# A change to a kernel

A Trainium2 kernel in Tile. Each change is traced through the code before it is run; then its result is given, and at the end why.

## The inputs

From the reference program:

~~~python
D_MODEL = 1024
BATCH = 1
SEQ = 2048
DEPTH = 1
BRANCH_WIDTH = D_MODEL // 2
N_BRANCH = 3
LN_EPS = 1e-5
RW_HEAD_DIM = 64
RW_HEADS = BRANCH_WIDTH // RW_HEAD_DIM
RW_DECAY_RANK = 64
RW_ICLR_RANK = 64
RW_GN_EPS = 64e-5
M2_HEAD_DIM = 64
M2_HEADS = BRANCH_WIDTH // M2_HEAD_DIM
M2_GROUPS = 2
M2_STATE = 128
M2_CONV = 4
M2_CHUNK = 128
M2_EPS = 1e-5
GLA_HEADS = 4
GLA_KEY_DIM = BRANCH_WIDTH // 2
GLA_VAL_DIM = BRANCH_WIDTH
GLA_GATE_RANK = 16
GLA_GATE_TAU = 16.0
GLA_CHUNK = 64
GLA_EPS = 1e-5
DEEPNORM_ALPHA = (2.0 * DEPTH) ** 0.25
DEEPNORM_BETA = (8.0 * DEPTH) ** -0.25
RW_SHIFT_WIDTH = 3 * BRANCH_WIDTH + RW_DECAY_RANK + RW_ICLR_RANK
M2_XBC_WIDTH = BRANCH_WIDTH + 2 * M2_GROUPS * M2_STATE
IN_SIZES = (RW_SHIFT_WIDTH, BRANCH_WIDTH,
            M2_XBC_WIDTH, M2_HEADS, BRANCH_WIDTH,
            GLA_KEY_DIM, GLA_KEY_DIM, GLA_VAL_DIM, GLA_GATE_RANK, BRANCH_WIDTH,
            N_BRANCH * D_MODEL)
IN_WIDTH = sum(IN_SIZES)
~~~

The reference program's inputs, by name, type and shape:

~~~text
x: float32 [1, 2048, 1024]
c: float32 [1, 1024]
ada_w: float32 [1, 1024, 3072]
ada_b: float32 [1, 3072]
w_in: float32 [1, 1024, 8344]
rw_mu: float32 [1, 1664]
rw_w0: float32 [1, 512]
rw_w_up: float32 [1, 64, 512]
rw_a0: float32 [1, 512]
rw_a_up: float32 [1, 64, 512]
rw_k_k: float32 [1, 512]
rw_k_a: float32 [1, 512]
rw_r_k: float32 [1, 8, 64]
rw_ln_g: float32 [1, 512]
rw_ln_b: float32 [1, 512]
m2_conv_w: float32 [1, 4, 1024]
m2_conv_b: float32 [1, 1024]
m2_dt_bias: float32 [1, 8]
m2_a_log: float32 [1, 8]
m2_d_skip: float32 [1, 8]
m2_norm_w: float32 [1, 512]
gla_gk_up: float32 [1, 16, 256]
gla_gk_b: float32 [1, 256]
gla_norm_w: float32 [1, 128]
w_branch: float32 [1, 3, 512, 1024]
w_out: float32 [1, 1024, 1024]
post_g: float32 [1, 1024]
post_b: float32 [1, 1024]
~~~

## The kernel

This version passes the check below. Parts that the changes do not touch are left out, as marked.

~~~python
from contextlib import contextmanager
import numpy as np
import concourse.bass as bass
from concourse import mybir
F32 = mybir.dt.float32
F32R = mybir.dt.float32r
U32 = mybir.dt.uint32
AF = mybir.ActivationFunctionType
ALU = mybir.AluOpType
AX = mybir.AxisListType
PSUM = bass.MemoryType.PSUM
P = 128
SEQ = 2048
D = 1024
T = 512
NQ = SEQ // T
KD = D // P
ALPHA = 2.0 ** 0.25
CH = 64
NCH = T // CH
NU = 4
RW_C = float(np.exp(-0.5))
_V = {}
# ... lines 24 to 29 left out
NVEC = _n
_C = {}
_n = 0
for _name, _cnt in (("ident", P), ("gmask", P), ("causal", P), ("bones", P), ("one", 1),
                    ("eps5", 1), ("epsgn", 1), ("epskk", 1), ("expkk", 1), ("m24", 1),
                    ("scan64", T), ("scan128", T), ("ones", P)):
    _C[_name] = _n
    _n += _cnt
NCON = _n
def consts():
    a = np.zeros((P, NCON), np.float32)
    def put(name, v):
        v = np.asarray(v, np.float32)
        a[:, _C[name]:_C[name] + v.shape[1]] = v
# ... lines 44 to 47 left out
    put("causal", i[:, None] <= i[None, :])
    put("bones", i[:, None] // 64 == i[None, :] // 64)
    put("one", np.ones((P, 1)))
    put("ones", np.ones((P, P)))
    t = np.arange(T)
    put("scan64", np.broadcast_to(t % CH != 0, (P, T)))
# ... lines 54 to 63 left out
SBUF_TAGS = {
    "wr": (K2, 4), "wh": (K2, 4), "wl": (K2, 4), "hTh": (K2, KD), "hTl": (K2, KD),
    "ar": (K4, 4), "bk": (K4, 4), "A": (K4, 8), "Tt": (K4, 2), "iN": (K4, 1), "iU": (K4, 1), "ld": (K4, 1),
    "v": (K2, 4), "k": (K2, 2), "y": (K2, 2), "G": (520, 1),
    "r": (K2, 1), "d": (K2, 1), "GI": (K2, 1), "ta": (K2, 1), "sq": (K2, 1), "kn": (K2, 1), "th": (K2, 1),
    "wm": (K2, 1), "sgo": (K2, 1), "p2": (K2, 1), "iX": (256, 1), "ysq": (K2, 1),
    "cA": (K2, 1), "cB": (K2, 1), "wn": (K2, 1), "SV": (K2, 2), "bt": (256, 2), "st": (K2, 2), "hs": (128, 8),
    "up": (K2, 2), "gu": (256, 1), "rs": (K2, 1),
}
PSUM_TAGS = {"mm": 2, "pA": 1, "pB": 1, "pC": 1, "pD": 2, "pE": 1}
DECAY, SOON, LATE, NEXT, STATS, TILE = 100, -100, 300, 80, 40, 40
BEFORE, GAP = 8, 6
def sb(g, tag, shape, dt=F32):
    n, bufs = SBUF_TAGS[tag]
    size = 1
    for x in shape[1:]:
        size *= x
    assert size <= n, (tag, shape)
    t = g.sp.tile([P, n], dt, name=tag, tag=tag, bufs=bufs)[0:shape[0], 0:size]
    if len(shape) == 3:
        t = t.rearrange("p (a b) -> p a b", a=shape[1])
    elif len(shape) == 4:
        t = t.rearrange("p (a b c) -> p a b c", a=shape[1], b=shape[2])
    return t
def small(g, tag, shape, bufs=2):
    return g.sp.tile(list(shape), F32, name=tag, tag=tag, bufs=bufs)
def pt(g, tag, shape=(P, T)):
    t = g.pp.tile([P, T], F32, name=tag, tag=tag, bufs=PSUM_TAGS[tag])
    size = 1
    for x in shape[1:]:
        size *= x
    t = t[0:shape[0], 0:size]
    if len(shape) == 3:
        t = t.rearrange("p (a b) -> p a b", a=shape[1])
    elif len(shape) == 4:
        t = t.rearrange("p (a b c) -> p a b c", a=shape[1], b=shape[2])
    return t
@contextmanager
def later(g, n):
    with g.tc.high_priority(-n):
        yield
TILES = {}
_cols = []
def _tile(key, first):
    TILES[key] = len(_cols)
    _cols.append(first)
# ... lines 110 to 126 left out
NTILE = len(_cols)
GV = 4232
PAIR = [(3200, 8, 0), (4744, 16, 32)]
def build(tc, A, out, dbg=None, nq=NQ):
    nc = tc.nc
    g = Ctx()
    g.tc, g.nc, g.A, g.nq = tc, nc, A, nq
    dbg = dbg or {}
    dram = tc.dram_tile
    g.y_dram = [dbg[f"y{b}"] if f"y{b}" in dbg else dram([512, SEQ], F32, name=f"yd{b}") for b in range(3)]
    g.acs_dram = dram([NQ, 8, T], F32, name="acsd")
    g.gate_dram = dram([1, D], F32, name="gated")
    g.gates_dram = dram([NQ, 24, P, T], F32, name="gatesd")
    with tc.tile_pool(name="base", bufs=1) as base, tc.tile_pool(name="sp", bufs=1) as sp, \
            tc.tile_pool(name="pp", bufs=1, space=PSUM) as pp:
        g.base, g.sp, g.pp = base, sp, pp
        vec = base.tile([P, NVEC], F32, name="vec")
        nc.sync.dma_start(vec, A["vec"])
        cs = base.tile([P, _C["scan64"]], F32, name="cs")
        nc.sync.dma_start(cs, A["con"][:, :_C["scan64"]])
        g.scan = [base.tile([P, T], F32, name=f"scan{n}") for n in (64, 128)]
        g.vec = vec
        g.v = lambda name, i=0: vec[:, _V[name] + i:_V[name] + i + 1]
        g.c = lambda name, n=1: cs[:, _C[name]:_C[name] + n]
        g.ident = g.c("ident", P)
        g.cmask = base.tile([P, P], U32, name="cmask")
        nc.vector.tensor_scalar(g.cmask, g.c("causal", P), 0.5, None, ALU.is_gt)
        g.ones = base.tile([P, P], F32R, name="onesr")
        ones = sb(g, "th", [P, P])
        nc.sync.dma_start(ones, A["con"][:, _C["ones"]:_C["ones"] + P])
        nc.scalar.copy(g.ones, ones)
        g.csil = base.tile([P, KD], F32, name="csil")
        srcs = []
        g.planned, g.gated = [0] * NQ, [0] * NQ
        for q in range(nq):
            srcs += m_weights(g, q) + r_weights(g, q)
        srcs += o_weights(g, nq)
        g.W = Weights(g, srcs, 3)
        xn = norm_x(g, 0)
        ada_begin(g)
        m = m_begin(g)
        for q in range(nq):
            m.hT = [], []
            for k in range(KD):
                if q == 0 and k % 2 == 0:
                    ada(g, k // 2)
                split_h(g, m, h[k] if q else norm_h(g, xn, k))
                gla_values(g, m, k, ("pA", "pB", "pC", "pE") if q else ("pB", "pC", "pD", "pD"))
            mamba_gla(g, m, q)
            if q == 0:
                r = r_begin(g, nq)
            r.hT = m.hT
            fill = Fill(g, r, q, ("r", "end"))
            rwkv(g, r, q, fill)
            if q + 1 < nq:
                xn, h = norm_x(g, q + 1), []
                for k in range(KD):
                    with later(g, TILE // 2 * k):
                        h.append(norm_h(g, xn, k))
            fill.rest()
        phase_o(g, out, nq)
def ada_tile(g, k, n, tag):
    w = sb(g, tag, [P, D])
    g.nc.sync.dma_start(w, g.A["ada_w"].rearrange("(k p) n -> k p n", p=P)[k][:, n * D:(n + 1) * D])
    return w
def ada_sum(g, k, w, acc):
    c = g.csil[:, k:k + 1]
    if k == 0:
        g.nc.vector.tensor_scalar(acc, w, c, None, ALU.mult)
    else:
        g.nc.vector.scalar_tensor_tensor(acc, w, c, acc, ALU.mult, ALU.add)
def ada_begin(g):
    nc = g.nc
    cv = g.vec[:, _V["c"]:_V["c"] + KD]
    th = sb(g, "p2", [P, KD])
    nc.scalar.activation(th, cv, AF.Tanh, scale=0.5)
    nc.vector.scalar_tensor_tensor(g.csil, th, 1.0, cv, ALU.add, ALU.mult)
    nc.vector.tensor_scalar(g.csil, g.csil, 0.5, None, ALU.mult)
    g.shift, g.scale1 = [], []
def ada(g, b):
# ... lines 207 to 209 left out
    N = 256
    row, acc = pt(g, "mm", [1, N]), sb(g, "ar", [P, N])
    for h in range(2):
        w = []
        for i, tag in enumerate(("A", "bk")):
            t = sb(g, tag, [P, KD // 2, N])
            nc.sync.dma_start(t, src[h][:, :, i * D + b * N:i * D + (b + 1) * N])
# ... lines 217 to 221 left out
    line = sb(g, "bt", [1, N])
    nc.scalar.copy(line, row)
    col = pt(g, "mm", [P, 2, 2])
    for i in range(2):
        nc.tensor.matmul(col[:, 0, i:i + 1], line[:, i * P:(i + 1) * P], g.c("one")[0:1], start=True, stop=True)
        nc.tensor.matmul(col[:, 1, i:i + 1], acc[:, i * P:(i + 1) * P], g.c("one"), start=True, stop=True)
    shift, scale1 = (g.base.tile([P, 2], F32, name=f"{n}{b}") for n in ("shift", "scale"))
    nc.vector.tensor_tensor(shift, col[:, 0], ab[:, 2 * b:2 * b + 2], ALU.add)
# ... lines 230 to 232 left out
def ada_gate(g):
# ... lines 234 to 236 left out
        ada_sum(g, k, ada_tile(g, k, 2, "A"), acc)
    gb = sb(g, "ld", [1, D])
    nc.sync.dma_start(gb, g.A["adabg"][None, :])
    for n in range(2):
        ns = slice(n * 512, (n + 1) * 512)
        ps = pt(g, "pB", [1, 512])
        nc.tensor.matmul(ps, g.c("one"), acc[:, ns], start=True, stop=True)
        nc.vector.scalar_tensor_tensor(gb[:, ns], ps, 1.0, gb[:, ns], ALU.add, ALU.add)
    nc.sync.dma_start(g.gate_dram, gb)
class Weights:
    def __init__(self, g, srcs, ahead):
        self.g, self.ahead = g, ahead
        self.srcs = [s[:, i:i + 512] for s in srcs for i in range(0, s.shape[1], 512)]
        self.packed = [s is g.A["w_pair"] for s in srcs for i in range(0, s.shape[1], 512)]
        self.i = 0
        self.ready = []
    def _fetch(self):
# ... lines 254 to 256 left out
        if self.packed[self.i - 1]:
            raw = sb(g, "wr", [P, KD, 64])
            nc.sync.dma_start(raw, src.rearrange("p (k n) -> p k n", k=KD))
            hi, lo = sb(g, "wh", [P, 4, P], F32R), sb(g, "wl", [P, 4, P], F32R)
            for i, t in enumerate((hi, lo)):
                split2(g, raw[:, 4 * i:4 * i + 4], t[:, :, 0:64], t[:, :, 64:128])
        else:
            hi, lo = sb(g, "wh", [P, 512], F32R), sb(g, "wl", [P, 512], F32R)
            load_split(g, src, hi, lo, "wr")
        self.ready.append((hi, lo))
    def fetch(self):
        while self.i < len(self.srcs) and len(self.ready) <= self.ahead:
            self._fetch()
    def next(self):
        self.fetch()
        return self.ready.pop(0)
def wtile(g, key):
    if key == "dtgk":
        return g.A["w_pair"]
    return g.A["w_gv"][key[1]] if key[0] == "gv" else g.A["w_in"][TILES[key]]
def proj(g, ps, hT):
    nc = g.nc
    hh, hl = hT
    for k in range(KD):
        if k % 4 == 0:
            wh, wl = g.W.next()
        a, b = (w[:, k % 4 * P:(k % 4 + 1) * P] for w in (wh, wl))
        nc.tensor.matmul(ps, a, hh[k], start=k == 0, stop=False)
        nc.tensor.matmul(ps, a, hl[k], start=False, stop=False)
        nc.tensor.matmul(ps, b, hh[k], start=False, stop=k == KD - 1)
def proj_pair(g, ps, hT):
    hh, hl = hT
    w = g.W.next()
    for k in range(KD):
        a = w[k // 4][:, k % 4]
        g.nc.tensor.matmul(ps, a, hh[k], start=k == 0, stop=False)
        g.nc.tensor.matmul(ps, a, hl[k], start=False, stop=k == KD - 1)
def split2(g, src, hi, lo):
    g.nc.scalar.copy(hi, src)
    g.nc.vector.tensor_tensor(lo, src, hi, ALU.subtract)
def colsum(g, ps, x, tags, start, stop):
    hi, lo = (sb(g, tag, [P, T], F32R) for tag in tags)
    split2(g, x, hi, lo)
    with later(g, TILE):
        g.nc.tensor.matmul(ps, g.ones, hi, start=start, stop=False)
        g.nc.tensor.matmul(ps, g.ones, lo, start=False, stop=stop)
def load_split(g, src, hi, lo, stage):
    raw = sb(g, stage, [P, src.shape[1]])
    g.nc.sync.dma_start(raw, src)
    split2(g, raw, hi, lo)
def norm_x(g, q):
    nc = g.nc
    xn = [sb(g, "A", [P, D]) for _ in range(T // P)]
    mv, rs = small(g, "omv", [P, 4, 2]), small(g, "ors", [P, 4])
    st = small(g, "ost", [P, 4, 2, 6], 1)
    for tb, x in enumerate(xn):
        nc.sync.dma_start(x, g.A["x"][q * T + tb * P:q * T + (tb + 1) * P, :])
        for i in range(2):
            nc.vector.bn_stats(st[:, tb, i], x[:, i * 512:(i + 1) * 512])
        nc.vector.bn_aggr(mv[:, tb], st[:, tb])
    nc.scalar.activation(rs, mv[:, :, 1], AF.Ln, bias=g.c("eps5"))
    nc.scalar.activation(rs, rs, AF.Exp, scale=-0.5)
    for tb, x in enumerate(xn):
        nc.vector.tensor_scalar(x, x, mv[:, tb, 0:1], rs[:, tb:tb + 1], ALU.subtract, ALU.mult)
    return xn
def norm_h(g, xn, k):
    nc = g.nc
    p = pt(g, ("pA", "pE")[k % 2])
    for tb in range(T // P):
        nc.tensor.transpose(p[:, tb * P:(tb + 1) * P], xn[tb][:, k * P:(k + 1) * P], g.ident)
    h = sb(g, KEYS[k], [P, T])
    nc.scalar.activation(h, p, AF.Identity, scale=g.scale1[k // 2][:, k % 2:k % 2 + 1],
                         bias=g.shift[k // 2][:, k % 2:k % 2 + 1])
    return h
def split_h(g, m, h):
    a, b = sb(g, "hTh", [P, T], F32R), sb(g, "hTl", [P, T], F32R)
    split2(g, h, a, b)
    m.hT[0].append(a)
    m.hT[1].append(b)
def mproj(g, hT):
    ps = pt(g, "mm")
    proj(g, ps, hT)
    return ps
def m_weights(g, q):
    keys = [("gv", k) for k in range(KD)] + ["dtgk"]
    keys += [("xbc", n) for n in (0, 1, 4, 6)]
    keys += [("z", 0), ("z", 1)]
    keys += [("xbc", n) for n in (2, 3, 5, 7)] + [("z", 2), ("z", 3)]
    keys += gate_keys(g, q, ("m", "g"))
    for hp in range(2):
        keys += [("gg", 2 * hp), ("gg", 2 * hp + 1)]
        for n in "qk":
            keys += gate_keys(g, q, ("m", n + str(hp))) + [("g" + n, hp)]
        keys += gate_keys(g, q, ("m", "e" + str(hp)))
    return [wtile(g, key) for key in keys]
def m_begin(g):
    nc, base = g.nc, g.base
    m = Ctx()
    m.cw = base.tile([P, 40], F32, name="cwh")
    nc.vector.tensor_scalar(m.cw, g.vec[:, _V["cw"]:_V["cw"] + 40], 0.5, None, ALU.mult)
    m.nw = base.tile([P, 5], F32, name="nwh")
    nc.vector.tensor_scalar(m.nw[:, 0:4], g.vec[:, _V["m2nw"]:_V["m2nw"] + 4], 0.5, None, ALU.mult)
    nc.vector.tensor_scalar(m.nw[:, 4:5], g.v("glanw"), 0.5, None, ALU.mult)
    m.gkup = sb(g, "gu", [48, 256])
    nc.sync.dma_start(m.gkup[32:48], g.A["gk_up"])
    m.ahead = base.tile([8, 1], F32, name="ahead")
    nc.scalar.activation(m.ahead, g.v("alog")[0:8], AF.Exp)
    nc.vector.tensor_scalar(m.ahead, m.ahead, -1.0, None, ALU.mult)
    m.halo = base.tile([P, 8, 3], F32, name="halo")
    nc.vector.memset(m.halo, 0.0)
    nc.sync.dma_start(g.scan[1], g.A["con"][:, _C["scan128"]:_C["scan128"] + T])
    m.state = [None, None]
    m.stbuf = [sb(g, "st", [P, 2, 4, 64]) for _ in range(2)]
    m.gstate = [None, None]
    return m
def mamba_gla(g, m, q):
    nc = g.nc
    m.att = []
    for i in range(2):
        a = sb(g, "A", [P, 4, P])
        nc.gpsimd.memset(a, 0.0)
        m.att.append(a)
    ps = pt(g, "mm")
    proj_pair(g, ps, m.hT)
    m.gkd, dt, x = sb(g, "wm", [48, T]), sb(g, "d", [8, T]), sb(g, "ysq", [48, T])
    nc.scalar.copy(x, ps[64:112])
    nc.vector.tensor_tensor(m.gkd[32:48], ps[32:48], x[32:48], ALU.add)
    nc.vector.scalar_tensor_tensor(dt, ps[0:8], g.v("dtb")[0:8], x[0:8], ALU.add, ALU.add)
    with later(g, DECAY):
        m_decays(g, m, q, dt)
    xs0 = sb(g, "bk", [P, 2, T])
    bc0 = sb(g, "ar", [P, 2, T])
    for n, o in ((0, xs0[:, 0]), (1, xs0[:, 1]), (4, bc0[:, 0]), (6, bc0[:, 1])):
        conv(g, m, n, o)
    if q == 0:
        ada_gate(g)
    mamba_group(g, m, q, 0, xs0, bc0)
    xs1 = sb(g, "bk", [P, 2, T])
    bc1 = sb(g, "ar", [P, 2, T])
    for n, o in ((2, xs1[:, 0]), (3, xs1[:, 1]), (5, bc1[:, 0]), (7, bc1[:, 1])):
        conv(g, m, n, o)
    mamba_group(g, m, q, 1, xs1, bc1)
    gates_ahead(g, m, q, ("m", "g"))
    for hp in range(2):
        gla(g, m, q, hp)
def m_decays(g, m, q, dt):
    nc = g.nc
    e, u, ln = (sb(g, tag, [8, T]) for tag in ("GI", "ta", "kn"))
    nc.scalar.activation(e, dt, AF.Abs)
    nc.scalar.activation(e, e, AF.Exp, scale=-1.0)
    nc.vector.tensor_scalar(u, e, 1.0, None, ALU.add)
    nc.scalar.activation(ln, u, AF.Ln)
    nc.vector.scalar_tensor_tensor(u, u, -1.0, e, ALU.add, ALU.subtract)
    nc.scalar.activation(e, ln, AF.Exp, scale=-1.0)
    nc.vector.tensor_tensor(u, u, e, ALU.mult)
    nc.vector.tensor_tensor(ln, ln, u, ALU.subtract)
    nc.vector.scalar_tensor_tensor(dt, dt, 0.0, ln, ALU.max, ALU.add)
    nc.vector.tensor_scalar(u, dt, m.ahead, None, ALU.mult)
    acs = sb(g, "ysq", [8, T])
    nc.vector.tensor_tensor_scan(acs, g.scan[1][0:8], u, 0.0, ALU.mult, ALU.add)
    nc.sync.dma_start(g.acs_dram[q], acs)
    p = pt(g, "pD", [P, 4, 2, 8])
    for b in range(4):
        nc.tensor.transpose(p[:, b, 0], dt[:, b * P:(b + 1) * P], g.ident[0:8, 0:8])
        nc.tensor.transpose(p[:, b, 1], acs[:, b * P:(b + 1) * P], g.ident[0:8, 0:8])
    m.tok = small(g, "tok", [P, 4, 2, 8])
    nc.vector.tensor_copy(m.tok, p)
def conv(g, m, i, o):
    nc = g.nc
    ps = mproj(g, m.hT)
    R = sb(g, "G", [P, T + 3])
    with later(g, SOON):
        nc.scalar.copy(R[:, 3:], ps)
        nc.scalar.activation(o, ps, AF.Identity, scale=m.cw[:, 24 + i:25 + i], bias=m.cw[:, 32 + i:33 + i])
    nc.vector.tensor_copy(R[:, 0:3], m.halo[:, i])
    nc.vector.tensor_copy(m.halo[:, i], R[:, T:T + 3])
    for j in range(3):
        nc.vector.scalar_tensor_tensor(o, R[:, j:j + T], m.cw[:, j * 8 + i:j * 8 + i + 1], o,
                                       ALU.mult, ALU.add)
    th = sb(g, "th", [P, T])
    nc.scalar.activation(th, o, AF.Tanh)
    nc.vector.scalar_tensor_tensor(o, th, 1.0, o, ALU.add, ALU.mult)
def silu2(g, m, o):
    ps = mproj(g, m.hT)
    th = sb(g, "th", [P, T])
    with later(g, SOON):
        g.nc.scalar.activation(th, ps, AF.Tanh, scale=0.5)
        g.nc.vector.scalar_tensor_tensor(o, th, 1.0, ps, ALU.add, ALU.mult)
def mamba_group(g, m, q, gr, xs, bc):
    nc = g.nc
# ... lines 447 to 460 left out
    for b in range(4):
# ... lines 462 to 473 left out
        nc.tensor.transpose(p1[:, 2 * P:3 * P], Bc[:, bs], g.ident)
        nc.tensor.matmul(p1[:, 3 * P:4 * P], Bc[:, bs], Cc[:, bs], start=True, stop=True)
        sv = sb(g, "SV", [P, 2, 4, 64])
        xdt, xe = sv[:, 0], sv[:, 1]
        nc.vector.tensor_tensor(xdt, p1[:, 0:256].rearrange("p (h x) -> p h x", h=4),
                                tdt[:, b, :, None].to_broadcast([P, 4, 64]), ALU.mult)
        bcb = sb(g, "iX", [P, 2, P])
        Bt, cbm = bcb[:, 0], bcb[:, 1]
        nc.scalar.copy(Bt, p1[:, 256:384])
        nc.vector.tensor_tensor(cbm, p1[:, 384:512], g.c("causal", P), ALU.mult)
        nc.vector.tensor_tensor(xe, xdt, de[:, :, None].to_broadcast([P, 4, 64]), ALU.mult)
# ... lines 485 to 489 left out
        st = m.state[gr]
        p2 = pt(g, "pD", [P, 2, 2, P])
        for h in range(4):
            nc.tensor.matmul(p2[64 * (h % 2):64 * (h % 2) + 64, 0, h // 2], xdt[:, h], att[:, h],
                             start=True, stop=True)
        if st is not None:
            for i in range(2):
                nc.tensor.matmul(p2[:, 1, i], st[:, i * P:(i + 1) * P], Cc[:, bs], start=True, stop=True)
            yo = sb(g, "bt", [P, 2, P])
            nc.vector.tensor_tensor(yo, p2[:, 1], ea[:, :, bs], ALU.mult)
            nc.vector.tensor_tensor(y[:, :, bs], p2[:, 0], yo, ALU.add)
        else:
            nc.scalar.copy(y[:, :, bs], p2[:, 0])
        p3 = pt(g, "pD", [P, 256])
        nc.tensor.matmul(p3, Bt, xe.rearrange("p h x -> p (h x)"), start=True, stop=True)
        ns = m.stbuf[gr][:, b % 2]
        nf = ns.rearrange("p h x -> p (h x)")
        if st is not None:
            nc.vector.tensor_tensor(ns, st.rearrange("p (h x) -> p h x", h=4),
                                    cd[:, :, None].to_broadcast([P, 4, 64]), ALU.mult)
            nc.vector.tensor_tensor(nf, nf, p3, ALU.add)
        else:
            nc.scalar.copy(nf, p3)
        m.state[gr] = nf
    pm = pt(g, "pD")
    for i in range(2):
        ti = 2 * gr + i
        nc.vector.scalar_tensor_tensor(y[:, i], xs[:, i], g.v("dskip", ti), y[:, i], ALU.mult, ALU.add)
        nc.vector.tensor_tensor(y[:, i], y[:, i], zg[:, i], ALU.mult)
        sq = sb(g, "sq", [P, T])
        nc.scalar.activation(sq, y[:, i], AF.Square)
        colsum(g, pm, sq, ("cB", "p2"), i == 0, i == 1)
    iv = sq
    nc.scalar.activation(iv, pm, AF.Ln, scale=0.25 / 256, bias=g.c("eps5"))
    nc.scalar.activation(iv, iv, AF.Exp, scale=-0.5)
    for i in range(2):
        ti = 2 * gr + i
        nc.vector.scalar_tensor_tensor(y[:, i], y[:, i], m.nw[:, ti:ti + 1], iv, ALU.mult, ALU.mult)
        nc.sync.dma_start(g.y_dram[1][ti * P:(ti + 1) * P, q * T:(q + 1) * T], y[:, i])
def gla_values(g, m, k, banks):
    nc = g.nc
    if k == 0:
        m.pv, m.vt = [pt(g, tag) for tag in banks], []
    wh, wl = g.W.next()
    for b, p in enumerate(m.pv):
        a, l = (h[k][:, b * P:(b + 1) * P] for h in m.hT)
        nc.tensor.matmul(p, a, wh, start=k == 0, stop=False)
        nc.tensor.matmul(p, a, wl, start=False, stop=False)
        nc.tensor.matmul(p, l, wh, start=False, stop=k == KD - 1)
    if k == KD - 1:
        for b, p in enumerate(m.pv):
            m.vt.append(sb(g, "v", [P, 4, P]))
            (nc.vector.tensor_copy if b % 2 else nc.scalar.copy)(m.vt[b].rearrange("p h x -> p (h x)"), p)
def gla(g, m, q, hp):
    nc = g.nc
    tau = 1.0 / 16.0
    f = lambda t: t.rearrange("p b l -> p (b l)")
    pg = pt(g, "pB")
    nc.tensor.matmul(pg, m.gkup[32:48, hp * P:(hp + 1) * P], m.gkd[32:48], start=True, stop=True)
    gb = g.v("gkb", hp)
    d1, d2, cs, E1 = (sb(g, tag, [P, 4, P]) for tag in ("d", "GI", "ta", "kn"))
    nc.scalar.activation(f(d1), pg, AF.Abs, bias=gb)
    nc.scalar.activation(d1, d1, AF.Exp, scale=-1.0)
    nc.scalar.activation(d1, d1, AF.Ln, bias=1.0)
    nc.vector.tensor_scalar(f(d2), pg, gb, 0.0, ALU.add, ALU.min)
    nc.vector.tensor_tensor(d2, d2, d1, ALU.subtract)
    nc.vector.tensor_tensor_scan(f(cs), g.scan[1], f(d2), 0.0, ALU.mult, ALU.add)
    nc.vector.tensor_tensor(d1, cs, cs[:, :, 63:64].to_broadcast([P, 4, P]), ALU.subtract)
    nc.vector.tensor_tensor(d2, cs, cs[:, :, 127:128].to_broadcast([P, 4, P]), ALU.subtract)
    nc.scalar.activation(E1, d1, AF.Exp, scale=tau)
    nc.scalar.activation(d1, d1, AF.Exp, scale=-tau)
    nc.scalar.activation(d2, d2, AF.Exp, scale=-tau)
    nc.scalar.activation(cs, cs, AF.Exp, scale=tau)
    dec = small(g, "gdec", [P, 4])
    nc.vector.tensor_copy(dec, cs[:, :, 127])
    sg = sb(g, "bk", [P, 2, T])
    for j in range(2):
        silu2(g, m, sg[:, j])
    gates_ahead(g, m, q, ("m", "q" + str(hp)))
    pq = mproj(g, m.hT)
    qg, qt = sb(g, "r", [P, T]), sb(g, "sgo", [P, T])
    with later(g, SOON):
        nc.vector.scalar_tensor_tensor(qg, pq, 0.125, f(cs), ALU.mult, ALU.mult)
        nc.vector.scalar_tensor_tensor(qt, pq, 0.125, f(E1), ALU.mult, ALU.mult)
    gates_ahead(g, m, q, ("m", "k" + str(hp)))
    pk = mproj(g, m.hT)
    gates_ahead(g, m, q, ("m", "e" + str(hp)))
    kt, ke = sb(g, "p2", [P, T]), sb(g, "iU", [P, T])
    with later(g, SOON):
        nc.vector.tensor_tensor(kt, pk, f(d1), ALU.mult)
        nc.vector.tensor_tensor(ke, pk, f(d2), ALU.mult)
    pk = pt(g, "pC", [P, 4, P])
    for b in range(4):
        nc.tensor.transpose(pk[:, b], ke[:, b * P:(b + 1) * P], g.ident)
    ket = sb(g, "cB", [P, 4, P])
    nc.scalar.copy(ket, pk)
    pa = [pt(g, tag, [P, 4, P]) for tag in ("pB", "pC")]
    for b in range(4):
        bs = slice(b * P, (b + 1) * P)
        for j in range(2):
            js = slice(64 * j, 64 * j + 64)
            nc.tensor.matmul(pa[j][:, b], kt[js, bs], qt[js, bs], start=True, stop=True)
    for j in range(2):
        nc.vector.copy_predicated(m.att[j], g.cmask[:, None, :].to_broadcast([P, 4, P]), pa[j])
    S = []
    cur = m.gstate[hp]
    pS = pt(g, "pE", [P, 4, P])
    for b in range(4):
        for j in range(2):
            nc.tensor.matmul(pS[64 * j:64 * j + 64, b], ket[:, b, 64 * j:64 * j + 64], m.vt[b][:, hp * 2 + j],
                             start=True, stop=True)
    for b in range(4):
        S.append(cur)
        ns = sb(g, "hs", [P, P])
        if cur is None:
            nc.scalar.copy(ns, pS[:, b])
        else:
            nc.vector.scalar_tensor_tensor(ns, cur, dec[:, b:b + 1], pS[:, b], ALU.mult, ALU.add)
        cur = ns
    m.gstate[hp] = cur
    pos = [pt(g, tag, [P, 4, P]) for tag in ("pB", "pC")]
    for j in range(2):
        for b in range(4):
            nc.tensor.matmul(pos[j][:, b], m.vt[b][:, hp * 2 + j], m.att[j][:, b], start=b == 0, stop=S[b] is None,
                             skip_group_check=True)
    for b in range(4):
        for j in range(2):
            js = slice(64 * j, 64 * j + 64)
            if S[b] is not None:
                nc.tensor.matmul(pos[j][:, b], S[b][js], qg[js, b * P:(b + 1) * P], start=False, stop=True,
                                 skip_group_check=True)
    os, iv = [], sb(g, "Tt", [P, 2, T])
    for j in range(2):
        po = pos[j]
        nc.scalar.activation(iv[:, j], f(po), AF.Square)
        o = sb(g, "y", [P, T])
        nc.vector.scalar_tensor_tensor(o, f(po), m.nw[:, 4:5], sg[:, j], ALU.mult, ALU.mult)
        pm = pt(g, ("pA", "pE")[j])
        colsum(g, pm, iv[:, j], (("SV", "p2"), ("th", "wn"))[j], True, True)
        os.append((o, pm))
    with later(g, TILE):
        for j, (o, pm) in enumerate(os):
            nc.scalar.activation(iv[:, j], pm, AF.Ln, scale=1.0 / P, bias=g.c("eps5"))
        nc.scalar.activation(iv, iv, AF.Exp, scale=-0.5)
        for j, (o, pm) in enumerate(os):
            h = hp * 2 + j
            nc.vector.tensor_tensor(o, o, iv[:, j], ALU.mult)
            nc.sync.dma_start(g.y_dram[2][h * P:(h + 1) * P, q * T:(q + 1) * T], o)
BORDER = (1, 2, 0)
HALF = 4
GATES = [(b, i) for i0 in range(0, KD, HALF) for b in BORDER for i in range(i0, i0 + HALF)]
AHEAD = {("r", "r0"): 1, ("r", "r1"): 1, ("r", "r2"): 1, ("r", "r3"): 1, ("r", "end"): 18, ("m", "e0"): 2}
def gate_keys(g, q, point):
    n = AHEAD.get(point, 0)
    at = g.planned[q]
    g.planned[q] += n
    return [("lg", b * 8 + i) for b, i in GATES[at:at + n]]
def gate_steps(g, m, q, n):
    nc = g.nc
    hh, hl = m.hT
    for _ in range(n):
        ps = pt(g, "mm")
        for k in range(KD):
            if k % 4 == 0:
                wh, wl = g.W.next()
            a, b = (w[:, k % 4 * P:(k % 4 + 1) * P] for w in (wh, wl))
            for i, (w, h) in enumerate(((a, hh), (a, hl), (b, hh))):
                nc.tensor.matmul(ps, w, h[k], start=k == 0 and i == 0, stop=k == KD - 1 and i == 2)
                yield
        t = sb(g, "th", [P, T])
        with later(g, SOON):
            nc.scalar.activation(t, ps, AF.Tanh, scale=0.5)
        nc.sync.dma_start(g.gates_dram[q, g.gated[q]], t)
        g.gated[q] += 1
def gates_ahead(g, m, q, point):
    for _ in gate_steps(g, m, q, AHEAD.get(point, 0)):
        pass
class Fill:
    def __init__(self, g, m, q, point):
        self.steps = gate_steps(g, m, q, AHEAD[point])
    def __call__(self, n):
        for _ in range(n):
            next(self.steps, None)
    def rest(self):
        for _ in self.steps:
            pass
def r_weights(g, q):
    keys = ["wdad"] + [("k", hp) for hp in range(NU)]
    for pts in ((("r", "r"),), (("v", "v"), ("g", "rg"))):
        for hp in range(NU):
            for point, key in pts:
                keys += gate_keys(g, q, ("r", point + str(hp))) + [(key, hp)]
    keys += gate_keys(g, q, ("r", "end"))
    return [wtile(g, key) for key in keys]
def r_begin(g, nq):
    nc, base = g.nc, g.base
    m = Ctx()
    v = g.vec
    nc.sync.dma_start(g.scan[0], g.A["con"][:, _C["scan64"]:_C["scan64"] + T])
    m.up = sb(g, "up", [P, 512], F32R), sb(g, "up", [P, 512], F32R)
    load_split(g, g.A["rw_up"], *m.up, "ysq")
    def vop(name, n, out, mul, add):
        t = base.tile([P, n], F32, name=out)
        nc.vector.tensor_scalar(t, v[:, _V[name]:_V[name] + n], mul, add, ALU.mult, ALU.add)
        return t
# ... lines 695 to 702 left out
    m.prev = base.tile([P, 13], F32, name="prev")
# ... lines 704 to 711 left out
def rwkv(g, m, q, fill):
    nc = g.nc
    wm = rw_mix(g, m, 12, "ysq")
    nc.scalar.activation(wm[0:64], wm[0:64], AF.Tanh)
    m.wm = sb(g, "wm", [P, T], F32R), sb(g, "wn", [P, T], F32R)
    split2(g, wm, *m.wm)
    sq = [sb(g, tag, [P, 2, T]) for tag in ("iN", "iU")]
    one = lambda i: sq[i // 2][:, i % 2]
    ks = []
    for i in range(NU):
# ... lines 722 to 724 left out
        if i == 2:
            rw_inverse_root(g, sq[0])
    hps = []
    for i, k in enumerate(ks):
        hps.append(rw_keys(g, m, q, i, (k, one(i)), str(i)))
        if i:
            rw_within(g, hps[i - 1])
        else:
            rw_length(g, one(3))
            rw_inverse_root(g, sq[1])
    rw_within(g, hps[-1])
    rw_inverse(g, m, q, hps)
    for i, h in enumerate(hps):
        rw_values(g, m, q, i, h, str(i))
    fill(BEFORE * 3 * KD)
    rw_merge(g, m, hps, fill)
    rw_norm(g, m, q, rw_chain(g, m, q, hps, fill))
def rw_mix(g, m, i, tag):
    nc = g.nc
    ps = mproj(g, m.hT)
    o = sb(g, tag, [P, T])
    mu = g.v("mu", i)
    with later(g, SOON):
        nc.scalar.activation(o, ps, AF.Copy, scale=m.mu1[:, i:i + 1])
        nc.vector.scalar_tensor_tensor(o[:, 1:T], ps[:, 0:T - 1], mu, o[:, 1:T], ALU.mult, ALU.add)
        nc.vector.scalar_tensor_tensor(o[:, 0:1], m.prev[:, i:i + 1], mu, o[:, 0:1], ALU.mult, ALU.add)
        nc.vector.tensor_copy(m.prev[:, i:i + 1], ps[:, T - 1:T])
    return o
def rw_raw_key(g, m, hp, sq):
    k = rw_mix(g, m, 4 + hp, ("k", "k", "y", "y")[hp])
    g.nc.scalar.activation(sq, k, AF.Square, scale=g.v("k_k", hp))
    return k
def rw_length(g, sq):
    pn = pt(g, "pD")
    g.nc.tensor.matmul(pn, g.c("bones", P), sq, start=True, stop=True)
    g.nc.scalar.activation(sq, pn, AF.Relu, bias=g.c("m24"))
def rw_inverse_root(g, sq):
    g.nc.scalar.activation(sq, sq, AF.Ln, scale=65536.0, bias=g.c("epskk"))
    g.nc.scalar.activation(sq, sq, AF.Exp, scale=-0.5, bias=g.c("expkk"))
def rw_keys(g, m, q, hp, ks, at):
    nc = g.nc
    h = Ctx()
    k, inv = ks
    cb = lambda t: t.rearrange("p (c t) -> p c t", c=NCH)
    col = lambda t: t[:, hp:hp + 1]
    pw, pa = pt(g, "pD"), pt(g, "pD")
    for n, (a, b) in enumerate(((0, 0), (0, 1), (1, 0))):
        for o, js in ((pw, slice(0, 64)), (pa, slice(64, 128))):
            nc.tensor.matmul(o, m.up[a][js, hp * P:(hp + 1) * P], m.wm[b][js], start=n == 0, stop=n == 2)
    cs = sb(g, "d", [P, T])
    nc.scalar.activation(cs, pw, AF.Tanh, scale=0.5, bias=col(m.w0h))
    nc.vector.tensor_scalar(cs, cs, 1.0, None, ALU.add)
    nc.vector.tensor_tensor_scan(cs, g.scan[0], cs, 0.0, ALU.mult, ALU.add)
    G = sb(g, "G", [P, NCH, CH + 1])
    nc.gpsimd.memset(G[:, :, 0:1], 1.0)
    nc.scalar.activation(G[:, :, 1:], cb(cs), AF.Exp, scale=-0.5 * RW_C)
    GI = sb(g, "GI", [P, T])
    nc.scalar.activation(GI, cs, AF.Exp, scale=0.5 * RW_C)
    h.gc = small(g, "gc", [P, NCH], 4)
    nc.vector.tensor_copy(h.gc, G[:, :, CH])
    ta = sb(g, "ta", [P, T])
    nc.scalar.activation(ta, pa, AF.Tanh, scale=0.5, bias=col(m.a0h))
# ... lines 787 to 793 left out
    nc.vector.tensor_scalar(ta, ta, col(m.kah), col(m.kab), ALU.mult, ALU.add)
    nc.vector.tensor_tensor(k, k, ta, ALU.mult)
    nc.vector.tensor_tensor(h.bk[:, :, 1], cb(k), cb(GI), ALU.mult)
    gates_ahead(g, m, q, ("r", "r" + at))
    r = rw_mix(g, m, hp, "r")
    nc.vector.tensor_tensor(h.ar[:, :, 1], cb(r), G[:, :, 1:], ALU.mult)
    nc.vector.scalar_tensor_tensor(k, r, col(m.rkh), k, ALU.mult, ALU.mult)
    h.rk = k
    return h
def rw_within(g, h):
    nc = g.nc
    h.A = [sb(g, "A", [P, NCH, P]) for _ in range(2)]
    p = [[pt(g, tag, [P, 4, P]) for tag in tags] for tags in (("pA", "pB"), ("pC", "pE"))]
    for c in range(NCH):
        for j in range(2):
            js = slice(64 * j, 64 * j + 64)
            nc.tensor.matmul(p[c // 4][j][:, c % 4], h.bk[js, c].rearrange("p x t -> p (x t)"),
                             h.ar[js, c].rearrange("p x t -> p (x t)"), start=True, stop=True)
    for i in range(2):
        for j in range(2):
            nc.vector.tensor_tensor(h.A[j][:, 4 * i:4 * i + 4], p[i][j],
                                    g.c("gmask", P)[:, None, :].to_broadcast([P, 4, P]), ALU.mult)
def rw_values(g, m, q, hp, h, at):
    nc = g.nc
    gates_ahead(g, m, q, ("r", "v" + at))
    h.v = rw_mix(g, m, 8 + hp, "v")
    pb = pt(g, "pA")
    nc.tensor.matmul(pb, g.c("bones", P), h.rk, start=True, stop=True)
    p2 = sb(g, "p2", [P, T])
    nc.vector.tensor_tensor(p2, pb, h.v, ALU.mult)
    gates_ahead(g, m, q, ("r", "g" + at))
    pg = mproj(g, m.hT)
    th = sb(g, "th", [P, T])
    nc.scalar.activation(th, pg, AF.Tanh, scale=0.5)
    sg = sb(g, "sgo", [P, T])
    nc.vector.scalar_tensor_tensor(sg, th, 1.0, pg, ALU.add, ALU.mult)
    nc.vector.scalar_tensor_tensor(p2, p2, m.lnb[:, hp:hp + 1], sg, ALU.add, ALU.mult)
    nc.sync.dma_start(m.sd[q * NU + hp, 0], sg)
    nc.sync.dma_start(m.sd[q * NU + hp, 1], p2)
def rw_inverse(g, m, ui, hps):
    nc = g.nc
    NH = 2 * NU
    nl = NH * NCH * 2
    view = lambda d: d[ui].rearrange("(b h c) (r t) -> r h c b t", h=NH, c=NCH, b=2, r=32)
    ud, td = view(m.ud), view(m.td)
    N = sb(g, "iN", [nl, 32, 32])
    for i, h in enumerate(hps):
        for j in range(2):
            hd = 2 * i + j
            nc.sync.dma_start(m.nd[ui, hd], h.A[j][0:64])
            for b in range(2):
                ln = (b * NH + hd) * NCH
                rows = slice(32 * b, 32 * b + 32)
                nc.sync.dma_start(N[ln:ln + NCH], m.nd[ui, hd, rows, :, rows].rearrange("r c t -> c r t"))
    U = sb(g, "iU", [nl, 32, 32])
# ... lines 849 to 857 left out
    V = sb(g, "iN", [nl, 32, 32])
# ... lines 859 to 869 left out
def rw_merge(g, m, hps, fill):
    nc = g.nc
    X = []
    for n in range(NU // 2):
# ... lines 874 to 876 left out
        for i in range(2):
            for c in range(NCH):
                for j in range(2):
                    nc.tensor.matmul(px[64 * j + 32:64 * j + 64, i, c], hps[2 * n + i].A[j][0:32, c, 32:64],
                                     T11[:, (2 * i + j) * NCH + c], start=True, stop=True)
        X.append(sb(g, ("kn", "d")[n], [P, 2, NCH, 32]))
        for j in range(2):
            rs = slice(64 * j + 32, 64 * j + 64)
            (nc.vector.tensor_copy if j else nc.scalar.copy)(X[n][rs], px[rs])
        fill(GAP)
    for n, Tt in enumerate(m.Tt):
        p = pt(g, ("pA", "pB")[n], [P, 2, NCH, 32])
        for i in range(2):
            for c in range(NCH):
                for j in range(2):
                    rs = slice(64 * j + 32, 64 * j + 64)
                    nc.tensor.matmul(p[64 * j:64 * j + 32, i, c], X[n][rs, i, c], Tt[rs, i, c, 32:64],
                                     start=True, stop=True)
        for j in range(2):
            rs = slice(64 * j, 64 * j + 32)
            (nc.vector.tensor_copy if j else nc.scalar.copy)(Tt[rs, :, :, 32:64], p[rs])
        fill(GAP)
def rw_chain(g, m, q, hps, fill):
    nc = g.nc
    S = m.state
    gc = small(g, "gcu", [P, NU, NCH])
    for i, h in enumerate(hps):
        nc.gpsimd.tensor_copy(gc[:, i], h.gc)
    pairs = [(i, h, j, slice(64 * j, 64 * j + 64)) for i, h in enumerate(hps) for j in range(2)]
    Tt = lambda i, js, c: m.Tt[i // 2][js, i % 2, c]
    SV, bt, P1, bank, ys = {}, {}, {}, {}, []
    def turn(c):
        if c % 2 == 0:
            pv = pt(g, "pD", [P, NU, P])
            for i, h in enumerate(hps):
                nc.tensor.transpose(pv[:, i], h.v[:, c * CH:(c + 2) * CH], g.ident)
            sv = sb(g, ("iN", "iU")[c // 2 % 2], [P, 2, NU, P])
            nc.scalar.copy(sv[64:128, 0], pv[0:64])
            nc.scalar.copy(sv[64:128, 1], pv[64:128])
            SV[c], SV[c + 1] = sv[:, 0], sv[:, 1]
        pb = pt(g, "pD", [P, NU, P])
        for i, h in enumerate(hps):
            nc.tensor.transpose(pb[:, i], h.bk[:, c].rearrange("p x t -> p (x t)"), g.ident)
        bt[c] = sb(g, "SV", [P, NU, P])
        nc.scalar.copy(bt[c], pb)
    def stateless(c):
        bank[c] = pt(g, ("pA", "pB")[c % 2], [P, 2, NU, CH])
        for i, h, j, js in pairs:
            nc.tensor.matmul(bank[c][js, 0, i], h.A[j][64:128, c, 0:64], SV[c][64:128, i, js],
                             start=i == 0, stop=True, skip_group_check=True)
        P1[c] = sb(g, "bt", [P, NU, CH])
        nc.scalar.copy(P1[c], bank[c][:, 0])
    turn(0)
    fill(GAP)
    stateless(0)
    for c in range(NCH):
# ... lines 933 to 936 left out
        if c % 2 == 0:
            y, py = sb(g, ("y", "y", "cA", "cB")[c // 2], [P, NU, P]), pt(g, "pE", [P, 2, NU, CH])
            ys.append(y)
        if S is not None:
            for i, h, j, js in pairs:
                nc.tensor.matmul(now[js, 0, i], h.ar[js, c, 0], S[js, i], start=i == 0, stop=True,
                                 skip_group_check=True)
            for i, h, j, js in pairs:
                nc.tensor.matmul(py[js, c % 2, i], h.ar[js, c, 1], S[js, i], start=i == 0 and c % 2 == 0,
                                 stop=False, skip_group_check=True)
            nc.vector.tensor_tensor(P1[c], now[:, 0], P1[c], ALU.add)
            fill(GAP)
        pu = bank[c][:, 1]
        for i, h, j, js in pairs:
            nc.tensor.matmul(pu[js, i], Tt(i, js, c), P1[c][js, i], start=False, stop=True, skip_group_check=True)
        for j in range(2):
            js = slice(64 * j, 64 * j + 64)
            (nc.vector.tensor_copy if j else nc.scalar.copy)(SV[c][0:64, :, js], pu[js])
        if c + 1 < NCH:
            stateless(c + 1)
        fill(GAP)
        for i, h, j, js in pairs:
            nc.tensor.matmul(now[js, 1, i], bt[c][:, i, js], SV[c][:, i, js], start=i == 0 and S is None,
                             stop=True, skip_group_check=True)
        for i, h, j, js in pairs:
            nc.tensor.matmul(py[js, c % 2, i], h.A[j][:, c, 64:128], SV[c][:, i, js],
                             start=i == 0 and S is None, stop=True, skip_group_check=True)
        if c % 2:
            for j in range(2):
                for n in range(2):
                    nc.scalar.copy(y[64 * n:64 * n + 64, :, 64 * j:64 * j + 64], py[64 * j:64 * j + 64, n])
        Sn = m.stbuf[:, c % 2]
        gb = gc[:, :, c:c + 1].to_broadcast([P, NU, CH])
        if S is None:
            nc.vector.tensor_tensor(Sn, now[:, 1], gb, ALU.mult)
        else:
            nc.vector.tensor_tensor(Sn, now[:, 1], S, ALU.add)
            nc.vector.tensor_tensor(Sn, Sn, gb, ALU.mult)
        S = Sn
    m.state = S
    return ys
def rw_norm(g, m, q, ys):
# ... lines 979 to 982 left out
    wide = lambda a: a[:, :, None].to_broadcast([P, ng, CH])
    for n, y in enumerate(ys):
        y8 = groups(y)
        nc.vector.reduce_sum(st[:, 0, n], y8, axis=AX.X)
        nc.vector.scalar_tensor_tensor(y8, wide(st[:, 0, n]), -1.0 / 64, y8, ALU.mult, ALU.add)
        sq = sb(g, "ysq", [P, ng, CH])
        nc.scalar.activation(sq, y8, AF.Square)
        nc.vector.reduce_sum(st[:, 1, n], sq, axis=AX.X)
# ... lines 991 to 1002 left out
        o = sb(g, ("ysq", "p2")[n % 2], [P, NU, P])
# ... lines 1004 to 1007 left out
KEYS = ("d", "GI", "ta", "kn", "r", "sq", "G", "sgo")
STAGE = ("SV", "wn", "SV", "rs")
def o_weights(g, nq):
    srcs = []
    for q in range(nq):
        assert g.planned[q] == len(GATES)
        srcs += [g.A["w_branch"][b * 8 + i] for b, i in GATES]
        for n in range(2):
            if n == 0 or q < nq - 1:
                srcs += [g.A["w_out"][n, k] for k in range(KD // 2)]
    return srcs
# ... lines 1019 to 1024 left out
                t = sb(g, "A", [P, 2, T], F32R)
# ... lines 1026 to 1096 left out
            def column(tb, k, w1, w2):
                mh, ml = (mg[k][:, i, tb * P:(tb + 1) * P] for i in range(2))
                nc.tensor.matmul(po[tb], mh, w1, start=k == 0, stop=False)
                nc.tensor.matmul(po[tb], mh, w2, start=False, stop=False)
                nc.tensor.matmul(po[tb], ml, w1, start=False, stop=k == KD - 1)
# ... lines 1102 to 1110 left out
                t = sb(g, ("th", "ysq")[tb % 2], [P, T])
# ... lines 1112 to 1138 left out
    def put(name, v):
        vec[:v.shape[0], _V[name]:_V[name] + v.shape[1]] = v
# ... lines 1141 to 1157 left out
    for c0, n, at in PAIR:
# ... lines 1159 to 1177 left out
def kernel(**inputs):
# ... lines 1179 to 1183 left out
    A = {k: nc.dram_tensor("in_" + k, v.shape, mybir.dt.from_np(v.dtype), kind="ExternalInput").ap()
         for k, v in arrays.items()}
    out = nc.dram_tensor("out_0_dram", (SEQ, D), F32, kind="ExternalOutput").ap()
# ... lines 1187 to 1191 left out
~~~

## The check

Each version is built for the chip and then run in the instruction-level simulator with its race detector on. The run must end, and the outputs must be finite and agree with the reference within bounds. A version can fail by a data race, a semaphore race, a deadlock, NaN or inf, wrong values, a read of memory that it has not written, or a refusal by the build. The simulator fills memory that was never written with NaN and refuses most reads of bytes that still belong to an earlier tile. Tile gives a tile its slot at its first write; tiles of one tag take their slots in the order in which the code first writes them, while other ready work may be reordered; a deadlock over slots is found when the kernel is built.

## Change 1, to the kernel above

~~~diff
--- before.py
+++ after.py
@@ -155,6 +155,8 @@
         ones = sb(g, "th", [P, P])
         nc.sync.dma_start(ones, A["con"][:, _C["ones"]:_C["ones"] + P])
         nc.scalar.copy(g.ones, ones)
+        g.bones = base.tile([P, P], F32R, name="bonesr")
+        nc.scalar.copy(g.bones, g.c("bones", P))
         g.csil = base.tile([P, KD], F32, name="csil")
         srcs = []
         g.planned, g.gated = [0] * NQ, [0] * NQ
@@ -294,12 +296,13 @@
 def split2(g, src, hi, lo):
     g.nc.scalar.copy(hi, src)
     g.nc.vector.tensor_tensor(lo, src, hi, ALU.subtract)
-def colsum(g, ps, x, tags, start, stop):
+def colsum(g, ps, x, tags, start, stop, ones=None):
+    ones = g.ones if ones is None else ones
     hi, lo = (sb(g, tag, [P, T], F32R) for tag in tags)
     split2(g, x, hi, lo)
     with later(g, TILE):
-        g.nc.tensor.matmul(ps, g.ones, hi, start=start, stop=False)
-        g.nc.tensor.matmul(ps, g.ones, lo, start=False, stop=stop)
+        g.nc.tensor.matmul(ps, ones, hi, start=start, stop=False)
+        g.nc.tensor.matmul(ps, ones, lo, start=False, stop=stop)
 def load_split(g, src, hi, lo, stage):
     raw = sb(g, stage, [P, src.shape[1]])
     g.nc.sync.dma_start(raw, src)
@@ -357,8 +360,10 @@
     m.nw = base.tile([P, 5], F32, name="nwh")
     nc.vector.tensor_scalar(m.nw[:, 0:4], g.vec[:, _V["m2nw"]:_V["m2nw"] + 4], 0.5, None, ALU.mult)
     nc.vector.tensor_scalar(m.nw[:, 4:5], g.v("glanw"), 0.5, None, ALU.mult)
-    m.gkup = sb(g, "gu", [48, 256])
-    nc.sync.dma_start(m.gkup[32:48], g.A["gk_up"])
+    m.gkup = [base.tile([48, 256], F32R, name=f"gkup{i}") for i in range(2)]
+    gu = sb(g, "gu", [48, 256])
+    nc.sync.dma_start(gu[32:48], g.A["gk_up"])
+    split2(g, gu[32:48], *(t[32:48] for t in m.gkup))
     m.ahead = base.tile([8, 1], F32, name="ahead")
     nc.scalar.activation(m.ahead, g.v("alog")[0:8], AF.Exp)
     nc.vector.tensor_scalar(m.ahead, m.ahead, -1.0, None, ALU.mult)
@@ -378,9 +383,11 @@
         m.att.append(a)
     ps = pt(g, "mm")
     proj_pair(g, ps, m.hT)
-    m.gkd, dt, x = sb(g, "wm", [48, T]), sb(g, "d", [8, T]), sb(g, "ysq", [48, T])
+    m.gkd = sb(g, "wm", [48, T], F32R), sb(g, "wn", [48, T], F32R)
+    dt, x = sb(g, "d", [8, T]), sb(g, "ysq", [48, T])
     nc.scalar.copy(x, ps[64:112])
-    nc.vector.tensor_tensor(m.gkd[32:48], ps[32:48], x[32:48], ALU.add)
+    nc.vector.tensor_tensor(x[32:48], ps[32:48], x[32:48], ALU.add)
+    split2(g, x[32:48], *(t[32:48] for t in m.gkd))
     nc.vector.scalar_tensor_tensor(dt, ps[0:8], g.v("dtb")[0:8], x[0:8], ALU.add, ALU.add)
     with later(g, DECAY):
         m_decays(g, m, q, dt)
@@ -545,7 +552,8 @@
     tau = 1.0 / 16.0
     f = lambda t: t.rearrange("p b l -> p (b l)")
     pg = pt(g, "pB")
-    nc.tensor.matmul(pg, m.gkup[32:48, hp * P:(hp + 1) * P], m.gkd[32:48], start=True, stop=True)
+    for n, (a, b) in enumerate(((0, 0), (0, 1), (1, 0))):
+        nc.tensor.matmul(pg, m.gkup[a][32:48, hp * P:(hp + 1) * P], m.gkd[b][32:48], start=n == 0, stop=n == 2)
     gb = g.v("gkb", hp)
     d1, d2, cs, E1 = (sb(g, tag, [P, 4, P]) for tag in ("d", "GI", "ta", "kn"))
     nc.scalar.activation(f(d1), pg, AF.Abs, bias=gb)
@@ -625,7 +633,7 @@
         o = sb(g, "y", [P, T])
         nc.vector.scalar_tensor_tensor(o, f(po), m.nw[:, 4:5], sg[:, j], ALU.mult, ALU.mult)
         pm = pt(g, ("pA", "pE")[j])
-        colsum(g, pm, iv[:, j], (("SV", "p2"), ("th", "wn"))[j], True, True)
+        colsum(g, pm, iv[:, j], (("SV", "p2"), ("th", "SV"))[j], True, True)
         os.append((o, pm))
     with later(g, TILE):
         for j, (o, pm) in enumerate(os):
@@ -756,7 +764,7 @@
     return k
 def rw_length(g, sq):
     pn = pt(g, "pD")
-    g.nc.tensor.matmul(pn, g.c("bones", P), sq, start=True, stop=True)
+    colsum(g, pn, sq, ("SV", "SV"), True, True, g.bones)
     g.nc.scalar.activation(sq, pn, AF.Relu, bias=g.c("m24"))
 def rw_inverse_root(g, sq):
     g.nc.scalar.activation(sq, sq, AF.Ln, scale=65536.0, bias=g.c("epskk"))
@@ -818,7 +826,7 @@
     gates_ahead(g, m, q, ("r", "v" + at))
     h.v = rw_mix(g, m, 8 + hp, "v")
     pb = pt(g, "pA")
-    nc.tensor.matmul(pb, g.c("bones", P), h.rk, start=True, stop=True)
+    colsum(g, pb, h.rk, ("cA", "cB"), True, True, g.bones)
     p2 = sb(g, "p2", [P, T])
     nc.vector.tensor_tensor(p2, pb, h.v, ALU.mult)
     gates_ahead(g, m, q, ("r", "g" + at))
~~~

### Trace

**Step 1. The hunks in order.**
- build: new base tile `bonesr` [128,128] F32R, written by `nc.scalar.copy` from `g.c("bones", P)`.
- colsum: optional `ones` operand; both matmuls use it.
- m_begin: `m.gkup` becomes two base tiles [48,256] F32R; the raw tile stays in tag "gu" and is split.
- mamba_gla: `m.gkd` becomes a pair in tags "wm" and "wn" (one slot each); the sum goes into `x[32:48]` (tag "ysq") and is split.
- gla, gate: one matmul into `pB` becomes three.
- gla, colsum tags for j=1: ("th","wn") becomes ("th","SV").
- rw_length: colsum with ("SV","SV") into `pD`, stationary `g.bones`.
- rw_values: colsum with ("cA","cB") into `pA`.

**Step 2. Who writes `g.bones`?** The `cs` DMA covers columns up to `_C["scan64"]` = 4·128 + 6 = 518, and bones is the fourth block, columns 384 to 511. The copy fills all 128 columns with 0s and 1s. Its readers, in rw_length and rw_values, come much later and are linked to the write by Tile. The 0/1 values convert exactly. The read has a writer under its own name.

**Step 3. gkup.** The DMA writes `gu[32:48]`, 16 partitions by 256. `split2(g, gu[32:48], *(t[32:48] ...))` writes hi on ScalarE and lo on VectorE, on the same 16 partitions. gla reads `m.gkup[a][32:48, hp*P:(hp+1)*P]`: columns 0–127 for hp=0, 128–255 for hp=1. Partitions 0–31 of these tiles are never written; does any operand read them? Every matmul slice begins at 32, so none does. The subtraction has two SBUF inputs, `gu` and hi, both starting at partition 32. The VectorE hang in the Trainium skill, "VectorE: DVE Perf Modes", needs inputs in different quadrants, so this instruction is not such a case.

**Step 4. gkd values.** `nc.scalar.copy(x, ps[64:112])` fills x[0:48] from 48 partitions of the projection bank. The next instruction computes `x[32:48] = ps[32:48] + x[32:48]` in place, elementwise, with one PSUM input and equal shapes [16,512]. `split2` then reads x[32:48]. The dt instruction reads only x[0:8], which the in-place write leaves alone. So w_lo and w_hi halves are summed once, as before, and hi + lo carries the same gate input.

**Step 5. Can the next "ysq" tile take x's bytes too soon?** `acs = sb(g, "ysq", [8, T])` is first written in m_decays. The release of x depends on all its accessors: the copy, the sum, both split instructions and dt. None of these needs acs: dt's first write needs ps, x, the dtb column and the "d" slot, and the split needs "wm" and "wn". The slot chain moves forward.

**Step 6. The single "wn" slot, held long.** It is now first written at the head of mamba_gla and last read in gla with hp=1. Between those, gla hp=0 used to write "wn" in its colsum, while the hp=1 gate matmul had yet to read gkd. Would that be a cycle? The diff changes exactly that use to "SV", so the printed gla no longer asks for "wn". conv, silu2, m_decays and the gate steps use G, th, GI, ta, kn and ysq. The hidden parts of mamba_group and ada_gate cannot be checked for "wn". After hp=1 the slot passes to rwkv's `m.wm[1]`, last read by rw_keys for hp=3, then to the next q. At q=1 the new pair waits for those reads, which stand earlier in the code. "wm" follows the same lifetime as before the change.

**Step 7. "SV" in gla.** Two slots. For j=0, hi is in SV slot a and lo in p2. For j=1, hi is in th and lo in SV slot b. Mamba's last SV tiles have their readers in mamba_group, all earlier. The next hp takes a and b again after the two colsum matmuls have read them. Each release requires `pA` or `pE`, whose prior users stand earlier. `kt` in p2 is read by the pa matmuls before the lo write. No holder needs a later SV tile.

**Step 8. rw_length.** hi and lo are two separate sb calls, so they take two SV slots; with one slot the subtraction would wait on itself, but `"SV": (K2, 2)` gives two. The first call uses slots a, b; the next call's hi waits for the previous subtract and matmul, and its lo waits for the second matmul. The last printed call, `rw_length(g, one(3))`, behaves alike, then bt[0] and bt[1] of rw_chain take the slots. Is sq overwritten early? `activation(sq, pn, AF.Relu...)` needs pn, whose matmuls need hi and lo, so both reads of sq are over. The matmuls' lower priority can delay pn but not change the "pD" order, since pw and pa are first written after it in code order.

**Step 9. rw_values.** Printed earlier users of "cB" are mamba's colsum and `ket`, both consumed. For hp=0..3 each pair cA/cB is read by two matmuls into `pA`, then p2 reads the bank. `ys` takes cA at c=4 and cB at c=6, after the four calls. The ys tiles live to rw_norm, which has no later colsum before it. `h.rk` lives in tags k or y and is read by the split. ys tiles 0 and 1 take the two "y" slots; the rk tiles in them are read in rw_values, earlier. No cycle in the printed lines; hidden lines of rw_inverse and rw_keys stay unjudged.

**Step 10. PSUM flags.** The gate loop gives start/stop as (T,F), (F,F), (F,T) over one [128,512] bank, products hi·hi, hi·lo, lo·hi. The first clears the bits over that bank's four quadrants; the others add, as the Trainium skill states in "PSUM — Partial Sum Buffer". colsum with True, True gives (T,F), (F,T). Each tile is a whole bank, so no other group shares it.

**Step 11. Operand rules for F32R.** Both operands of each changed matmul are F32R and come from instructions whose output is F32R. K=16 at partitions 32–47 sits in one row group on both operands, with N=512 and M=128. The skill states 32-row sub-arrays and starts at 0/32/64/96; it gives no F32R limit on rows. Its remark that float32r forces the full col_grp changes nothing at M=128.

**Step 12. Precision.** The dropped lo·lo term of the gate is second order in the rounding residue. The 0/1 stationary sums hi + lo of squares and of rk, so the result stays close to the fp32 sums. The group mask and orientation are unchanged, as bones is symmetric.

**Step 13. Space.** The growth is 512 + 2·1024 = 2560 bytes per partition. With K2 = 512 and K4 = 1024 floats inferred from the shapes, the tags take 57·2048 + 21·4096 + 2080 + 1024 + 2048 + 4096 + 1024 = 213,024 bytes. That already exceeds 208 KiB (212,992) in a version that builds, so the limit in force must be larger, at most 224 KiB = 229,376. Printed base and small tiles add roughly 11 KB, and 2560 more gives about 227 KB. NVEC and hidden base tiles keep this from being exact; a small risk remains.

**Step 14. Weighing.** No fault follows from the printed lines. The riskiest new access is the long hold of "wn" across the first gla colsum, closed by `(("SV", "p2"), ("th", "SV"))[j]`. Residual risks are a hidden user of "wn" in mamba_group, which would deadlock, and the tight space. The forecast is that the version passes.

Verdict before the run: it passes the check (chance of passing: 82 in 100).

### Result

The version passed the check. It also gave the right result on a Trainium2 chip.

## Why change 1 passed

A near version deadlocked:

~~~text
DeadlockException: Deadlock detected!
Tile gkup_126 (needed by I-130, InstTensorTensor from kernel.py::298) is waiting for a slot of tag 'gkup' (without tag= or offset=, a tile's tag is its name) of pool 'base' (bufs=1); all of that tag's slots are held by gkup_125.
Tile G_2592 (needed by I-2593, InstMemset from kernel.py::787) is waiting for a slot of tag 'G' (without tag= or offset=, a tile's tag is its name) of pool 'sp' (bufs=1); all of that tag's slots are held by G_2467.
[cut]
~~~

From that version to this one:

~~~diff
--- before.py
+++ after.py
@@ -361,5 +361,5 @@
     nc.vector.tensor_scalar(m.nw[:, 0:4], g.vec[:, _V["m2nw"]:_V["m2nw"] + 4], 0.5, None, ALU.mult)
     nc.vector.tensor_scalar(m.nw[:, 4:5], g.v("glanw"), 0.5, None, ALU.mult)
-    m.gkup = [base.tile([48, 256], F32R, name="gkup") for _ in range(2)]
+    m.gkup = [base.tile([48, 256], F32R, name=f"gkup{i}") for i in range(2)]
     gu = sb(g, "gu", [48, 256])
     nc.sync.dma_start(gu[32:48], g.A["gk_up"])
~~~

The easiest place to break was the new pair `m.gkup`. It is allocated in `base`, opened by `tc.tile_pool(name="base", bufs=1)`, without a `tag=`. The message states the rule: without `tag=` or `offset=`, a tile's tag is its name. With `bufs=1`, two live tiles of one name compete for one slot.

The near version gave both the name `gkup`. `split2` writes hi into the first, `gkup_125`. The subtract that writes lo (I-130) then needs the slot for `gkup_126`. The first tile is held until the last gate matmul in `gla` has read it. That loop also needs the second tile, at `(1, 0)`, so neither side can go on. The wait on `G_2592` is likely a consequence further down the blocked program. The build finds the cycle, so nothing reached a chip.

`name=f"gkup{i}"` gives two tags with one slot each, so neither tile waits for the other's slot.

The other new pair, `m.gkd`, takes one slot each of "wm" and "wn". `(("SV", "p2"), ("th", "SV"))[j]` keeps the first head pair's colsum off "wn" while `gkd` is still to be read.

The trace in hindsight. The forecast was right, but no step tested the names of the two `gkup` tiles. Step 3 checked only writers, slices and quadrants, and step 1 said only "two base tiles". Step 6, on the long hold of "wn", was the deciding step of the trace and holds on the printed lines.

Step 8 is false in "pw and pa are first written after it in code order": for `rw_length(g, one(3))`, `rw_keys` for hp=0 has already run and written its `pw` and `pa`.

Steps 6, 9 and 13 leaned on left-out lines; step 13 also guessed the space limit. The tag sum of 213,024 bytes recounts correctly. The pass settles space and any hidden user of "wn".

To carry over. When a change turns one tile into several live tiles of a `bufs=1` pool without `tag=`, check that each has its own name, since the name is the tag. When it lengthens the hold of a one-slot tag, check every use of that tag between its first write and last read.
